# A change to a kernel

A Trainium2 kernel in Tile. Each change is traced through the code before it is run; then its result is given, and at the end why.

## The inputs

From the reference program:

~~~python
D_MODEL = 2048
BATCH = 1
SEQ = 128
DEPTH = 2
DEC_BATCH = 1
DEC_SEQ = 512
PAST_LEN = 256
GRID_W = 64
HEAD_DIM = 128
Q_BLOCK = 128
WINDOW = 128
ROPE_THETA = 10000.0
EPS = 1e-6
NEG_INF = -1e30
N_EVEN = (DEPTH + 1) // 2
N_ODD = DEPTH // 2
MIX_W = D_MODEL
HALF_W = MIX_W // 2
A_HEADS = HALF_W // HEAD_DIM
A_KV = A_HEADS // 4
A_GROUP = A_HEADS // A_KV
A_W = A_HEADS * HEAD_DIM
A_KV_W = A_KV * HEAD_DIM
B_W = HALF_W
C_HEADS = HALF_W // (2 * HEAD_DIM)
C_V_DIM = 2 * HEAD_DIM
C_QK_W = 2 * C_HEADS * HEAD_DIM
C_W = C_HEADS * C_V_DIM
D_HEADS = HALF_W // HEAD_DIM
D_KV = D_HEADS // 4
D_GROUP = D_HEADS // D_KV
D_W = D_HEADS * HEAD_DIM
D_KV_W = D_KV * HEAD_DIM
EVEN_SPLIT = (A_W, A_KV_W, A_KV_W, A_W, B_W, B_W, B_W, B_W)
ODD_SPLIT = (C_QK_W, C_QK_W, C_W, C_W, D_W, D_KV_W, D_KV_W, D_W)
EVEN_IN = sum(EVEN_SPLIT)
ODD_IN = sum(ODD_SPLIT)
kernel_name = 'hybrid_diffusion_prefix_trunk_step'
~~~

The reference program's inputs, by name, type and shape:

~~~text
x_prompt: float32 [1, 128, 2048]
x_sample: float32 [1, 512, 2048]
cache_a_k: float32 [1, 1, 2, 256, 128]
cache_a_v: float32 [1, 1, 2, 256, 128]
cache_c_k: float32 [1, 1, 2, 4, 256, 128]
cache_c_v: float32 [1, 1, 4, 256, 256]
cache_d_k: float32 [1, 1, 2, 256, 128]
cache_d_v: float32 [1, 1, 2, 256, 128]
c: float32 [1, 2048]
c_ctx: float32 [2048]
norm_g: float32 [2, 2048]
ada_w: float32 [2, 2048, 6144]
ada_b: float32 [2, 6144]
ev_w_in: float32 [1, 2048, 6656]
ev_w_out: float32 [1, 2048, 2048]
a_q_norm: float32 [1, 128]
a_k_norm: float32 [1, 128]
a_sink: float32 [1, 8]
b_conv: float32 [1, 3, 1024]
od_w_in: float32 [1, 2048, 6656]
od_w_out: float32 [1, 2048, 2048]
c_q_norm: float32 [1, 128]
c_k_norm: float32 [1, 128]
c_lambda: float32 [1, 4, 128]
c_out_norm: float32 [1, 256]
d_q_norm: float32 [1, 128]
d_k_norm: float32 [1, 128]
~~~

## The kernel

This version passes the check below. Parts that the changes do not touch are left out, as marked.

~~~python
import math
from contextlib import ExitStack
import ml_dtypes
import numpy as np
import concourse.bass as bass
import concourse.tile as tile
from concourse import mybir
from concourse._compat import with_exitstack
F32 = mybir.dt.float32
F32R = mybir.dt.float32r
BF16 = mybir.dt.bfloat16
AF = mybir.ActivationFunctionType
ALU = mybir.AluOpType
AX = mybir.AxisListType
PSUM = bass.MemoryType.PSUM
DRAM = bass.MemoryType.DRAM
P = 128
D = 2048
KT = D // P
NS = 512
NP = 128
NT = NS + NP
HALF = NT // 2
CTX = 256
EPS = 1e-6
DONE = object()
LAM_INIT = 0.8 - 0.6 * math.exp(-0.3 * 1)
SCALE = P ** -0.5
SPLIT = slice(NS, NT)
EV = {n: o for n, o in zip(("q", "k", "v", "g", "u", "b", "c", "h"),
                           (0, 1024, 1280, 1536, 2560, 3584, 4608, 5632))}
OD = {n: o for n, o in zip(("cq", "ck", "cv", "cg", "dq", "dk", "dv", "dg"),
                           (0, 1024, 2048, 3072, 4096, 5120, 5376, 5632))}
P_BUFS = 4
W_BUFS = 4
TRANS = [0, 3, 4, 5]
GRACE = 3
RAW_AHEAD = 5
SPLIT_AHEAD = 3
N_FILL0 = 9
N_FILL1 = 13
FILL0 = 0.85
FILL1 = 1.2
FILL2 = 1.0
@with_exitstack
def trunk_kernel(ctx: ExitStack, tc: tile.TileContext, I: dict, O: dict):
    nc = tc.nc
    V, A, PE, G = nc.vector, nc.scalar, nc.tensor, nc.gpsimd
    const = ctx.enter_context(tc.tile_pool(name="const", bufs=1))
    hpool = ctx.enter_context(tc.tile_pool(name="h", bufs=1))
    wpool = ctx.enter_context(tc.tile_pool(name="w", bufs=W_BUFS))
    small = ctx.enter_context(tc.tile_pool(name="small", bufs=4))
    dram = ctx.enter_context(tc.tile_pool(name="scratch", bufs=1, space=DRAM))
    pproj = ctx.enter_context(tc.tile_pool(name="pproj", bufs=1, space=PSUM))
    pS = ctx.enter_context(tc.tile_pool(name="pS", bufs=1, space=PSUM))
    pT = ctx.enter_context(tc.tile_pool(name="pT", bufs=2, space=PSUM))
    def psT():
        return pT.tile([P, 512], F32, tag="T", name="T")
    def load_rows(dst, name):
        nc.sync.dma_start(dst, I[name][0].partition_broadcast(P))
    pools = {}
    def open_pool(name):
        pools[name] = tc.tile_pool(name=name, bufs=1, reuse_waits="tile")
        pools["cur"] = pools[name].__enter__()
    def close(name):
        pools.pop(name).__exit__(None, None, None)
    ident = const.tile([P, P], F32, name="ident")
    half = const.tile([P, 8], F32, name="half")
    V.memset(half, -0.5)
    sT = const.tile([P, KT, 32], F32, name="sT")
    V.memset(sT, 0.0)
    vec = const.tile([P, 160], F32, name="vec")
    open_pool("start")
    sp = pre = pools["cur"]
    rows_a = wpool.tile([P, P], F32, tag="raw", name="rows_a")
# ... lines 76 to 80 left out
    rows_b = wpool.tile([P, P], F32, tag="raw", name="rows_b")
# ... lines 82 to 86 left out
    ada_t = [pre.tile([P, 4096], F32, name=f"ada{i}") for i in range(2)]
    ada_sb = pre.tile([P, 512], F32, name="ada_sb")
    h_t = [pre.tile([P, NT], F32, name=f"ht{i}") for i in range(2)]
    th = wpool.tile([32, P], F32, tag="raw", name="th")
    A.activation(th, rows_a[0:32, :], AF.Tanh, scale=0.5)
    V.scalar_tensor_tensor(out=rows_a[0:32, :], in0=th, scalar=1.0, in1=rows_a[0:32, :],
                           op0=ALU.add, op1=ALU.mult)
# ... lines 94 to 102 left out
    ones = const.tile([P, 32], F32, name="ones")
    V.memset(ones, 1.0)
    mod = [const.tile([P, 48, 2], F32, name=f"mod{l}") for l in range(2)]
    gsc = [const.tile([P, KT, 2], F32, name=f"gsc{l}") for l in range(2)]
    hgt = [const.tile([P, KT, 2], F32, name=f"hgt{l}") for l in range(2)]
    def ada_done(l, cb, h=0, n=4):
        fs = slice(cb * 4 + 2 * h, cb * 4 + 2 * h + n)
        which, k0 = cb // 4, (cb % 4) * 4 + 2 * h
        ks = slice(k0, k0 + n)
        if which == 1:
            V.scalar_tensor_tensor(out=gsc[l][:, ks, :], in0=mod[l][:, fs, :], scalar=1.0,
                                   in1=norm_g[l][:, ks][:, :, None].to_broadcast([P, n, 2]),
                                   op0=ALU.add, op1=ALU.mult)
        elif which == 2:
            V.tensor_scalar(hgt[l][:, ks, :], mod[l][:, fs, :], 0.5, None, ALU.mult)
    def ada_src(l, cb, kt, n):
        return I["ada_w"][l, kt * P:(kt + n) * P, cb * 512:(cb + 1) * 512].rearrange("(k p) n -> p k n", p=P)
    def add_bias(l, cb, red, h=0, n=4):
        fs = slice(cb * 4 + 2 * h, cb * 4 + 2 * h + n)
        V.tensor_tensor(mod[l][:, fs, :], red, ada_b[l][:, fs][:, :, None].to_broadcast([P, n, 2]), op=ALU.add)
    def ada_on_pe(l, cb, h=0, n=4):
# ... lines 124 to 138 left out
        red = small.tile([P, n, 2], F32, tag="red", name="red", bufs=2)
# ... lines 140 to 143 left out
    def ada_on_dve(blocks, tags=("acc0", "acc1", "adaw", "adaw", "adaw", "ada_sb2")):
        wt = tags[2:5]
        bufs = 3 if wt[0] == wt[1] else 1
        for l, cb in blocks:
            ap = pools["cur"]
            acc = [ap.tile([P, 512], F32, tag=tags[c], name=f"acc{c}", bufs=1) for c in range(2)]
            for kt in range(KT):
                w = ap.tile([P, 512], F32, tag=wt[kt % 3], name="adaw", bufs=bufs)
                nc.sync.dma_start(w, ada_src(l, cb, kt, 1).rearrange("p k n -> p (k n)"))
                for c in range(2):
                    if kt == 0:
                        V.tensor_scalar(acc[c], w, sT[:, kt, c:c + 1], None, ALU.mult)
                    else:
                        V.scalar_tensor_tensor(out=acc[c], in0=w, scalar=sT[:, kt, c:c + 1], in1=acc[c],
                                               op0=ALU.mult, op1=ALU.add)
                yield
            s = psT()
            for g in range(4):
                c, h = g // 2, g % 2
                PE.matmul(s[32 * g:32 * g + 32, 0:256], ones, acc[c][:, h * 256:(h + 1) * 256],
                          start=True, stop=True, tile_position=(0, 32 * g))
            sb = ap.tile([P, 256], F32, tag=tags[5], name="ada_sb2", bufs=1)
            A.copy(sb, s[:, 0:256])
            t = psT()
            for j in range(2):
                PE.transpose(t[:, j * P:(j + 1) * P], sb[:, j * P:(j + 1) * P], ident)
            t = t[:, 0:256].rearrange("p (j c h x) -> p h j c x", j=2, c=2, h=2)
            for h in range(2):
                add_bias(l, cb, t[:, h, :, :, 0], h, 2)
            ada_done(l, cb)
            ready.add((l, cb))
            yield
    ready = set()
    def need(l, n, fill):
        while (l, 8 + n // 4) not in ready:
            next(fill)
    def split(hi, lo, x):
        A.activation(hi, x, AF.Copy)
        V.tensor_sub(lo, x, hi)
    hs = {}
    def new_h(k):
        t = hpool.tile([P, 2, NT], F32R, tag=f"h{k}", name=f"h{k}")
        hs[k] = t[:, 0, :], t[:, 1, :]
        return hs[k]
    def load_raw(w_ap, col, qd, js=(0, 4)):
        raw = wpool.tile([P, js[1] - js[0], P], F32, tag="raw", name="raw")
        nc.sync.dma_start(raw, w_ap[(qd * 4 + js[0]) * P:(qd * 4 + js[1]) * P, col:col + P]
                          .rearrange("(k p) n -> p k n", p=P))
        return raw
    def split_w(raw):
        wh = wpool.tile(raw.shape, F32R, tag="wh", name="wh")
        wl = wpool.tile(raw.shape, F32R, tag="wl", name="wl")
        split(wh, wl, raw)
        return wh, wl
    HV = ((0, slice(0, HALF)), (1, slice(HALF, NT)))
    def proj_q(pp, part, qd, pos, halves=HV, alone=False, js=(0, 4)):
        wh, wl = part
        for half_i, sl in halves:
            ps = pp[half_i][:, 0:HALF]
            for j in range(*js):
                hi, lo = hs[qd * 4 + j]
                i = j - js[0]
                PE.matmul(ps, wh[:, i, :], hi[:, sl], start=(j == js[0] if alone else (pos == 0 and j == 0)), stop=False)
                PE.matmul(ps, wh[:, i, :], lo[:, sl], start=False, stop=False)
                PE.matmul(ps, wl[:, i, :], hi[:, sl], start=False, stop=(j == js[1] - 1 if alone else (pos == 3 and j == 3)))
    def new_pp(i):
        if i == 2:
            t = pS.tile([P, 1024], F32, tag="S", name="Sp")
            return t[:, 0:512], t[:, 512:1024]
        return tuple(pproj.tile([P, 512], F32, tag=f"p{h}{i}", name=f"p{h}") for h in "ab")
    prep, attn = [], []
    def advance(queue, n):
        for g in queue[:n]:
            if next(g, DONE) is DONE:
                queue.remove(g)
    def drain(queue):
        while queue:
            advance(queue, 1)
    credit = [0.0]
    def slot(fill=None, rate=0.0):
        advance(prep, len(prep))
        advance(attn, 1)
        credit[0] += rate
        while credit[0] >= 1.0:
            next(fill, None)
            credit[0] -= 1.0
    def run_tiles(jobs, w_ap, make_h, fill=None, rate=0.0, ahead=None, order=(0, 1, 2, 3), before=None,
                  last=None, by_half=False, trans=[], grace=0, cut=None):
        if trans:
            lp = tc.tile_pool(name="lead", bufs=1, side="right")
            lead_pool = lp.__enter__()
            sums = {n: lead_pool.tile([P, NT], F32, name=f"sum{n}") for n in trans}
            held = [n for n in range(2 + len(trans)) if n not in trans]
            leads = [n for m in range(len(held) + 1) for n in trans[m:m + 1] + held[m:m + 1]]
            leads += trans[len(held) + 1:]
        else:
            leads, held, lp = list(range(min(3, len(jobs)))), [], None
        lead = len(leads)
        pps = {n: (sums[n][:, 0:HALF], sums[n][:, HALF:NT]) if n in trans
               else new_pp(1 + held.index(n) if trans else n) for n in leads}
        units = [(pos, qd, js) for pos, qd in enumerate(order) for js in (cut if cut and pos == 3 else [(0, 4)])]
        for ui, (pos, qd, js) in enumerate(units):
            parts = {n: split_w(load_raw(w_ap, jobs[n][0], qd, js)) for n in leads[:W_BUFS]}
            for hv in [HV[:1], HV[1:]] if by_half and pos == 0 else [HV]:
                for k in range(4 * qd + js[0], 4 * qd + js[1]):
                    make_h(k, hv) if by_half else make_h(k)
                for n in leads:
                    if ahead and n == leads[1] and ui + 1 < len(units):
                        ahead(*units[ui + 1][1:])
                    if n not in parts:
                        parts[n] = split_w(load_raw(w_ap, jobs[n][0], qd, js))
                    if n in trans:
                        pp = new_pp(0)
                        proj_q(pp, parts[n], qd, pos, alone=True, js=js)
                        for i, sl in HV:
                            if ui == 0:
                                A.copy(pps[n][i], pp[i][:, 0:HALF])
                            else:
                                V.tensor_add(pps[n][i], pps[n][i], pp[i][:, 0:HALF])
                    else:
                        proj_q(pps[n], parts[n], qd, pos, hv, js=js)
                    advance(attn, 1)
        quarters = [(col, qd) for col, _ in jobs[lead:] for qd in range(4)]
        raws, parts = {}, {}
        def run_ahead(t):
            for i in range(len(raws), min(t + RAW_AHEAD, len(quarters))):
                raws[i] = load_raw(w_ap, *quarters[i])
                j = len(parts)
                if j < t + SPLIT_AHEAD and j <= i:
                    parts[j] = split_w(raws[j])
            for j in range(len(parts), min(t + SPLIT_AHEAD, len(quarters))):
                parts[j] = split_w(raws[j])
        def begin(fn, pp):
            g = fn(pp)
            if g is not None:
                prep.append(g)
                advance(prep, 1)
        def settle():
            while pending:
                n = pending.pop(0)
                drain(prep)
                if before:
                    before(n)
                begin(jobs[n][1], pps[n])
            drain(prep)
        pending = list(range(lead))
        run_ahead(0)
        t = 0
        if before:
            settle()
        else:
            n = pending.pop(0)
            begin(jobs[n][1], pps[n])
        for i in range(lead, len(jobs)):
            fn = jobs[i][1]
            pp = new_pp((i - lead) % 2)
            split_last = last is not None and i == len(jobs) - 1
            for qd in range(4):
                proj_q(pp, parts[t], qd, qd, HV[:1] if split_last else HV)
                if before and qd == 0:
                    before(i)
                t += 1
                run_ahead(t)
                if pending and not prep:
                    n = pending.pop(0)
                    begin(jobs[n][1], pps[n])
                slot(fill, rate)
            if split_last:
                first = last(pp, 0)
                next(first)
                for qd in range(4):
                    proj_q(pp, parts[t - 4 + qd], qd, qd, HV[1:])
                    next(first, None)
                for _ in last(pp, 1):
                    pass
                return
            drain(prep)
            if i >= lead + grace and pending:
                settle()
            if lp and not pending and not prep:
                lp.__exit__(None, None, None)
                lp = None
            begin(fn, pp)
    def stage(ap, pp):
        s = ap.tile([P, NT], F32, tag="stg", name="stg", bufs=2)
        for i, sl in HV:
            A.copy(s[:, sl], pp[i][:, 0:HALF])
        return s
    def to_rows(src, sample):
        t = psT()
        for i, b in enumerate(range(4) if sample else (4,)):
            PE.transpose(t[:, i * P:(i + 1) * P], src(b), ident)
        return t if sample else t[:, 0:P]
    def cols_of(t):
        return lambda b: t[:, b * P:(b + 1) * P]
    def gate(ap, pp, dst):
        t = ap.tile([P, NT], F32, tag="stg", name="gt_t", bufs=2)
        for i, sl in HV:
            A.activation(t[:, sl], pp[i][:, 0:HALF], AF.Tanh, scale=0.5)
            V.scalar_tensor_tensor(out=dst[:, sl], in0=t[:, sl], scalar=1.0, in1=pp[i][:, 0:HALF],
                                   op0=ALU.add, op1=ALU.mult)
    def k_gen(ap, pp, tag, src, gain, new_out):
        raw = ap.tile([P, 2, P], F32, tag="ctxk", name="ctxk", bufs=1)
        nc.sync.dma_start(raw, src.rearrange("(c p) d -> p c d", p=P))
        x = stage(ap, pp)
        yield
        ss = small.tile([P, 5], F32, tag="ss", name="ss")
        kg = ap.tile([P, 5, P], F32, tag="rp", name="kg", bufs=3)
        junk = ap.tile([P, P], F32, tag="junk", name="junk", bufs=1)
        for sample in (True, False):
            t = to_rows(cols_of(x), sample)
            for i, b in enumerate(range(4) if sample else (4,)):
                A.activation(junk, t[:, i * P:(i + 1) * P], AF.Square, accum_out=ss[:, b:b + 1])
            if sample:
                V.tensor_mul(kg[:, 0:4, :], t.rearrange("p (b f) -> p b f", b=4),
                             gain[:, None, :].to_broadcast([P, 4, P]))
            else:
                V.tensor_mul(kg[:, 4, :], t, gain)
        r = small.tile([P, 5], F32, tag="r", name="r")
        V.tensor_scalar(ss, ss, 1.0 / P, EPS, ALU.mult, ALU.add)
        G.tensor_tensor(r, ss, half[:, 0:5], op=ALU.pow)
        V.tensor_mul(kg, kg, r[:, :, None].to_broadcast([P, 5, P]))
        nc.gpsimd.dma_start(new_out, kg[:, 4, :])
        m1 = ap.tile([P, 4, P], F32, tag="rp", name="m1", bufs=3)
        m2 = ap.tile([P, 4, P], F32, tag="rp", name="m2", bufs=3)
        x = kg[:, 0:4, :].rearrange("p b (a h f) -> p (b a) h f", a=2, h=2)
        y = m1.rearrange("p b (a h f) -> p (b a) h f", a=2, h=2)
        z = m2.rearrange("p b (a h f) -> p (b a) h f", a=2, h=2)
        V.tensor_mul(y, x, cosR[:, :, None, :].to_broadcast([P, 8, 2, 32]))
        V.scalar_tensor_tensor(out=z[:, :, 0, :], in0=x[:, :, 1, :], scalar=-1.0, in1=sinR,
                               op0=ALU.mult, op1=ALU.mult)
        V.tensor_mul(z[:, :, 1, :], x[:, :, 0, :], sinR)
        V.tensor_add(m1, m1, m2)
        yield
        yield
        drain(attn)
        hi, lo = (ap.tile([P, 896], F32R, tag=tag + t, name=tag + t) for t in "hl")
        st[tag] = (hi, lo)
        t = psT()
        for c in range(2):
            PE.transpose(t[:, c * P:(c + 1) * P], raw[:, c, :], ident)
        split(hi[:, 0:CTX], lo[:, 0:CTX], t[:, 0:CTX])
        t = to_rows(lambda b: m1[:, b, :], True)
        split(hi[:, CTX:CTX + NS], lo[:, CTX:CTX + NS], t)
        t = to_rows(lambda b: kg[:, b, :], False)
        split(hi[:, CTX + NS:CTX + NT], lo[:, CTX + NS:CTX + NT], t)
    def q_gen(ap, pp, tag, gain, then=None, wait=True):
        x = ap.tile([P, NT], F32, tag="stg", name="qx", bufs=2)
        sq = ap.tile([P, NT], F32, tag="stg", name="qsq", bufs=2)
# ... lines 393 to 395 left out
        sw = ap.tile([P, NS], F32, tag="rp", name="qsw", bufs=3)
# ... lines 397 to 399 left out
        m = ap.tile([P, NS], F32, tag="rp", name="qm", bufs=3)
# ... lines 401 to 407 left out
        sb = ap.tile([96, 256], F32, tag="qs", name="qs", bufs=1)
# ... lines 409 to 414 left out
        u = small.tile([P, 6], F32, tag="ss", name="u")
# ... lines 416 to 418 left out
        r6 = small.tile([P, 6], F32, tag="r" + tag, name="r" + tag, bufs=1)
        G.tensor_tensor(r6, u, half[:, 0:6], op=ALU.pow)
        r = [r6[:, c:c + 1] for c in (0, 3, 1, 4, 5)]
        hi, lo = (ap.tile([P, NT], F32R, tag=tag + t, name=tag + t) for t in "hl")
# ... lines 423 to 427 left out
    def ctx_v(ap, src, hi, lo, w):
        raw = ap.tile([P, 2, w], F32, tag="ctxv", name="ctxv", bufs=1)
        nc.sync.dma_start(raw, src.rearrange("(c p) d -> p c d", p=P))
        split(hi[:, 0:2, :], lo[:, 0:2, :], raw)
    def v_gen(ap, pp, src, new_out, w=P, j=0, then=None):
        x = stage(ap, pp)
        yield
        if j == 0:
            drain(attn)
            st["v"] = tuple(ap.tile([P, 7, w], F32R, tag=t, name=t) for t in ("vh", "vl"))
            ctx_v(ap, src, *st["v"], w)
        hi, lo = st["v"]
        cols = slice(j * P, (j + 1) * P)
        t = to_rows(cols_of(x), True)
        split(hi[:, 2:6, cols], lo[:, 2:6, cols], t.rearrange("p (b f) -> p b f", b=4))
        t = to_rows(cols_of(x), False)
        vp = ap.tile([P, P], F32, tag="vp", name="vp", bufs=1)
        V.tensor_copy(vp, t)
        split(hi[:, 6, cols], lo[:, 6, cols], vp)
        nc.gpsimd.dma_start(new_out, vp)
        if then:
            attn.append(then())
    def soft(ap, width, s, n, rsc, nsink=None, sink=None):
        nm = small.tile([P, 1], F32, tag="nm", name="nm")
        V.tensor_reduce(nm, s, axis=AX.X, op=ALU.max, negate=True)
        if sink is None:
            V.tensor_scalar(nm, nm, rsc, None, ALU.mult)
        else:
            V.tensor_scalar(nm, nm, rsc, nsink, ALU.mult, ALU.min)
        p = ap.tile([P, width], F32, tag="P", name="p", bufs=P_BUFS)
        l = small.tile([P, 1], F32, tag="l", name="l")
        A.activation(p[:, 0:n], s, AF.Exp, scale=rsc, bias=nm, accum_out=l)
        if sink is not None:
            es = small.tile([P, 1], F32, tag="es", name="es")
            A.activation(es, sink, AF.Exp, bias=nm)
            V.tensor_add(l, l, es)
        rl = small.tile([P, 1], F32, tag="rl", name="rl")
        V.reciprocal(rl, l)
        return p, rl, l
    def pt_group(ap, pieces):
        t = psT()
        n = len(pieces) * P
        for i, p in enumerate(pieces):
            PE.transpose(t[:, i * P:(i + 1) * P], p, ident)
        hi = ap.tile([P, 512], F32R, tag="pth", name="pth", bufs=2)
        lo = ap.tile([P, 512], F32R, tag="ptl", name="ptl", bufs=2)
        split(hi[:, 0:n], lo[:, 0:n], t[:, 0:n])
        return hi, lo
    def scores(q, blk, k, segs, masks=()):
        s = pS.tile([P, 1024], F32, tag="S", name="S")
        bs = slice(blk * P, (blk + 1) * P)
        for dst, k0, n in segs:
            ms = [(m, o) for m, o in masks if dst <= o < dst + n]
            d, ks = s[:, dst:dst + n], slice(k0, k0 + n)
            PE.matmul(d, q[0][:, bs], k[0][:, ks], start=True, stop=False)
            PE.matmul(d, q[0][:, bs], k[1][:, ks], start=False, stop=False)
            PE.matmul(d, q[1][:, bs], k[0][:, ks], start=False, stop=not ms)
            for i, (m, o) in enumerate(ms):
                PE.matmul(s[:, o:o + P], identb, m, start=False, stop=(i == len(ms) - 1))
        return s
    PROMPT_SEGS = [(0, CTX + NS - P, 2 * P)]
    DENSE_SEGS = [(128, 0, 384), (512, 384, 384)]
    def blk_plan(blk, banded):
        if blk == 4:
            return PROMPT_SEGS, (), P, 2 * P, [6]
        if not banded:
            return DENSE_SEGS, (), 128, 896, [0, 1, 2, 3, 4, 5]
        lo_b, hi_b = max(0, blk - 1), min(3, blk + 1)
# ... lines 496 to 503 left out
    def pair_gen(ap, width, k, banded, emit, done, sinks):
        v = st["v"]
        ps, pts, os = {}, {}, {}
        def plan(u):
            return blk_plan(u, banded)
        def groups(u, cs):
            last = len(plan(u)[4])
            for c0 in cs:
                if c0 < last:
                    pts[u, c0] = pt_group(ap, [p[:, c * P:(c + 1) * P] for c in range(c0, min(c0 + 2, last))
                                               for p in ps[u]])
        def weigh(u, cs):
            chunks = plan(u)[4]
            if u not in os:
                os[u] = psT()[:, 0:256]
            for c0 in cs:
                for i in range(c0, min(c0 + 2, len(chunks))):
                    c, js, pt = chunks[i], slice((i - c0) * 256, (i - c0) * 256 + 256), pts[u, c0]
                    PE.matmul(os[u], v[0][:, c, :], pt[0][:, js], start=(i == 0), stop=False)
                    PE.matmul(os[u], v[0][:, c, :], pt[1][:, js], start=False, stop=False)
                    PE.matmul(os[u], v[1][:, c, :], pt[0][:, js], start=False, stop=(i == len(chunks) - 1))
            if max(cs) + 2 >= len(chunks):
                emit(u, os.pop(u))
        def score(u, j):
            segs, masks, lo, hi, _ = plan(u)
            q = st[f"q{j}"]
            s = scores(q, u, k, segs, masks)
            p, rl, _ = soft(ap, width, s[:, lo:hi], hi - lo, q[2][u], *sinks[j])
            V.tensor_scalar(p[:, 0:hi - lo], p[:, 0:hi - lo], rl, None, ALU.mult)
            ps.setdefault(u, []).append(p)
# ... lines 534 to 549 left out
    CS = ((0, slice(0, HALF), slice(0, HALF), 0),
          (1, slice(HALF, NS), slice(0, NS - HALF), 0),
          (1, slice(NS, NT), slice(NS - HALF, HALF), 1))
    TOKS = ((slice(0, NS), 0), (SPLIT, 1))
    band = const.tile([P, 3, P], BF16, name="band")
    mask_lo, mask_hi, identb = (band[:, i, :] for i in range(3))
    tables = const.tile([P, 1536], F32, name="tables")
    cosR, sinR = (tables[:, o:o + 256].rearrange("p (b f) -> p b f", f=32) for o in (0, 256))
    cosT, sinT = tables[:, 512:1024], tables[:, 1024:1536]
    gain_rows = const.tile([P, 3, P], F32, name="gain_rows")
    gains = {n: vec[:, 154 + i:155 + i] for i, n in enumerate(("a_q_norm", "c_q_norm", "d_q_norm"))}
    gains.update({n: gain_rows[:, i, :] for i, n in enumerate(("a_k_norm", "c_k_norm", "d_k_norm"))})
    sink = const.tile([P, 8], F32, name="sink")
    nsink = const.tile([P, 8], F32, name="nsink")
    nlam = const.tile([P, 1], F32, name="nlam")
    ada_rest = [(0, cb) for cb in range(8, 12)] + [(1, cb) for cb in (4, 0, 5, 1, 6, 2, 7, 3, 8, 9, 10, 11)]
    fill0 = ada_on_dve(ada_rest[:N_FILL0], ("acc0", "acc1", "adaw", "adaw", "adaw", "z"))
    fill1 = ada_on_dve(ada_rest[N_FILL0:N_FILL1])
    fill2 = ada_on_dve(ada_rest[N_FILL1:], ("k0h", "k0l", "q0h", "q0l", "q1h", "k1h"))
    ydram = [dram.tile([P, NT], F32, name=f"yd{k}") for k in range(KT)]
    x0dram = [dram.tile([P, 4 * NT + 1], F32, name=f"x0d{g}") for g in range(4)]
    xdram = [dram.tile([P, NT], F32, name=f"xd{k}") for k in range(KT)]
    y = [None] * KT
    st = {}
    def save_y(*ks):
        for k in ks:
            nc.gpsimd.dma_start(ydram[k], y[k])
    def y_maker(tags, width, held=()):
        def make(k):
            if k in held:
                drain(attn)
                t = y[k]
            else:
                t = pools["cur"].tile([P, width], F32, tag=tags[k % len(tags)], name="yin", bufs=4 // len(tags))[:, 0:NT]
                nc.sync.dma_start(t, ydram[k])
            hi, lo = new_h(k)
            split(hi, lo, t)
        return make
    xTm = [sp.tile([P, 4 * NT + 1], F32, name=f"xT{g}") for g in range(4)]
    xT = [t[:, 0:4 * NT].rearrange("p (j t) -> p j t", j=4) for t in xTm]
    rx = sp.tile([P, 5], F32, name="rx")
    rows = tables[:, 0:NT]
    def x_load(b):
        src = I["x_sample"][0, b * P:(b + 1) * P, :] if b < 4 else I["x_prompt"][0]
        ts = []
        for g in range(2):
            ts.append(hpool.tile([P, 1024], F32, tag=f"h{15 - 2 * b - g}", name="xb"))
            nc.sync.dma_start(ts[g], src[:, g * 1024:(g + 1) * 1024])
        return ts
    def x_block(b, ts):
        s4 = small.tile([P, 2], F32, tag="s4", name="s4")
        for g in range(4):
            ta = psT()
            for j in range(4):
                o = g % 2 * 512 + j * P
                PE.transpose(ta[:, j * P:(j + 1) * P], ts[g // 2][:, o:o + P], ident)
            (A.copy if g == 3 else V.tensor_copy)(xT[g][:, :, b * P:(b + 1) * P],
                                                  ta.rearrange("p (j t) -> p j t", j=4))
            if g % 2 == 0:
                junk = pS.tile([P, 1024], F32, tag="S", name="sqj")
                A.activation(junk, ts[g // 2], AF.Square, accum_out=s4[:, g // 2:g // 2 + 1])
        ss = small.tile([P, 1], F32, tag="nm", name="ssx")
        V.tensor_reduce(ss, s4, axis=AX.X, op=ALU.add)
        V.tensor_scalar(ss, ss, 1.0 / D, EPS, ALU.mult, ALU.add)
        G.tensor_tensor(rx[:, b:b + 1], ss, half[:, 0:1], op=ALU.pow)
    def x_rows(bs):
        t = psT()
        for i, b in enumerate(bs):
            PE.matmul(t[:, i * P:(i + 1) * P], rx[:, b:b + 1].to_broadcast([P, P]), ident, start=True, stop=True)
        A.copy(rows[:, bs[0] * P:(bs[-1] + 1) * P], t[:, 0:len(bs) * P])
    def ada_group(g, js):
        for cb in (4 + g, g):
            ada_on_pe(0, cb, js[0] // 2, js[1] - js[0])
        if g == 3 and js[1] == 4:
            for i, n in enumerate(("a_k_norm", "c_k_norm", "d_k_norm")):
                load_rows(gain_rows[:, i, :], n)
            nc.sync.dma_start(band, I["k_band"])
            load_rows(sink, "a_sink")
    xs = [x_load(b) for b in range(5)]
    for b in range(5):
        x_block(b, xs[b])
    ada_on_pe(0, 4)
    x_rows((0, 1, 2, 3))
    x_rows((4,))
    ada_on_pe(0, 0)
    def h0_maker(k):
        x = xT[k // 4][:, k % 4, :]
        t = h_t[k % 2]
        for sl, c in TOKS:
            V.scalar_tensor_tensor(out=t[:, sl], in0=x[:, sl], scalar=gsc[0][:, k, c:c + 1], in1=rows[:, sl],
                                   op0=ALU.mult, op1=ALU.mult)
        hi, lo = new_h(k)
        for sl, c in TOKS:
            A.activation(hi[:, sl], t[:, sl], AF.Identity, bias=mod[0][:, k, c:c + 1])
            V.scalar_tensor_tensor(out=lo[:, sl], in0=t[:, sl], scalar=mod[0][:, k, c:c + 1], in1=hi[:, sl],
                                   op0=ALU.add, op1=ALU.subtract)
        for g in {4: (0,), 8: (1,), 12: (2,), 13: (3,)}.get(k, ()):
            V.tensor_copy(xTm[g][:, 4 * NT:], lo[:, 0:1])
            nc.gpsimd.dma_start(x0dram[g], xTm[g])
        if k == KT - 1:
            nc.sync.dma_start(tables, I["k_tables"])
            close("start")
            V.tensor_scalar(nsink, sink, -1.0, None, ALU.mult)
            open_pool("even")
    def k_job(tag, src, gain, new_out):
        return lambda pp: k_gen(pools["cur"], pp, tag, src, gains[gain], new_out)
    def v_job(src, new_out, *a):
        return lambda pp: v_gen(pools["cur"], pp, src, new_out, *a)
    def q_job(tag, gain, then=None):
        return lambda pp: q_gen(pools["cur"], pp, tag, gains[gain], then)
    def y_pair(i):
        t = pools["cur"].tile([P, 2, NT], F32, tag="y", name="y", bufs=2)
        y[i], y[i + 1] = t[:, 0, :], t[:, 1, :]
        return t
    gated = {}
    def gate_job(i):
        def f(pp):
            if i - i % 2 not in gated:
                gated[i - i % 2] = y_pair(i - i % 2)
            gate(pools["cur"], pp, y[i])
        return f
    def pair_then(width, kk, i, banded, gated):
        def then():
            t = gated[i] if i in gated else y_pair(i)
            def emit(blk, o):
                d, o = t[:, :, blk * P:(blk + 1) * P], o.rearrange("p (j q) -> p j q", j=2)
                if i in gated:
                    V.tensor_mul(d, o, d)
                else:
                    A.copy(d, o)
            def done():
                if i in gated:
                    save_y(i, i + 1)
            sinks = [(nsink[:, j:j + 1], sink[:, j:j + 1]) if banded else () for j in (i, i + 1)]
            return pair_gen(pools["cur"], width, st[kk], banded, emit, done, sinks)
        return then
    def late_gate_job(i, load=False):
        def f(pp):
            ap = pools["cur"]
            if i < 8:
                drain(attn)
            if load and i % 2 == 0:
                y_pair(i)
                for k in (i, i + 1):
                    nc.sync.dma_start(y[k], ydram[k])
            t = ap.tile([P, NT], F32, tag="stg", name="gt_t", bufs=2)
            g = ap.tile([P, NT], F32, tag="rp", name="gg", bufs=3)
            for j, sl in HV:
                A.activation(t[:, sl], pp[j][:, 0:HALF], AF.Tanh, scale=0.5)
                V.scalar_tensor_tensor(out=g[:, sl], in0=t[:, sl], scalar=1.0, in1=pp[j][:, 0:HALF],
                                       op0=ALU.add, op1=ALU.mult)
            V.tensor_mul(y[i], y[i], g)
            if not load:
                save_y(i)
        return f
    def u_job(pp):
        st["u"] = stage(pools["cur"], pp)
    def c_job(i):
        def f(pp):
            ap = pools["cur"]
            z = ap.tile([P, 644], F32, tag="z", name="z", bufs=1)
            for c in (0, 513, 514, 643):
                V.memset(z[:, c:c + 1], 0.0)
            u = st["u"]
            V.tensor_mul(z[:, 1:1 + HALF], pp[0][:, 0:HALF], u[:, 0:HALF])
            V.tensor_mul(z[:, 1 + HALF:1 + NS], pp[1][:, 0:NS - HALF], u[:, HALF:NS])
            V.tensor_mul(z[:, 515:643], pp[1][:, NS - HALF:HALF], u[:, SPLIT])
            t = ap.tile([P, 642], F32, tag="rp", name="cv", bufs=3)
            V.tensor_scalar(t, z[:, 0:642], conv_w[:, 0, i:i + 1], None, ALU.mult)
            for j in (1, 2):
                V.scalar_tensor_tensor(out=t, in0=z[:, j:j + 642], scalar=conv_w[:, j, i:i + 1], in1=t,
                                       op0=ALU.mult, op1=ALU.add)
            st["cv"] = t
        return f
    def b_job(i):
        def f(pp):
            if i % 2 == 0:
                y_pair(8 + i)
            t, d = st["cv"], y[8 + i]
            V.tensor_mul(d[:, 0:HALF], pp[0][:, 0:HALF], t[:, 0:HALF])
            V.tensor_mul(d[:, HALF:NS], pp[1][:, 0:NS - HALF], t[:, HALF:NS])
            V.tensor_mul(d[:, SPLIT], pp[1][:, NS - HALF:HALF], t[:, 514:642])
        return f
    jobs = []
    def b_tiles(i):
        for n, fn in (("u", u_job), ("c", c_job(i)), ("b", b_job(i)), ("h", late_gate_job(8 + i))):
            jobs.append((EV[n] + i * P, fn))
    for i in range(4):
        kv, h = i // 2, 2 * i
        if i % 2 == 0:
            jobs.append((EV["k"] + kv * P, k_job("k0", I["cache_a_k"][0, 0, kv], "a_k_norm", O["new_a_k"][0, 0, kv])))
            jobs.append((EV["v"] + kv * P, v_job(I["cache_a_v"][0, 0, kv], O["new_a_v"][0, 0, kv])))
        jobs.append((EV["q"] + h * P, q_job("q0", "a_q_norm")))
        jobs.append((EV["q"] + (h + 1) * P, q_job("q1", "a_q_norm", pair_then(640, "k0", h, True, gated))))
        b_tiles(i)
        for j in (h, h + 1):
            jobs.append((EV["g"] + j * P, late_gate_job(j) if i else gate_job(j)))
    for i in range(4, 8):
        b_tiles(i)
    u0, c0, b0, h0, g0, g1 = jobs[4:10]
    jobs[0:10] = [u0, jobs[0], jobs[1], g0, jobs[2], jobs[3], g1, c0, b0, h0]
    run_tiles(jobs, I["ev_w_in"][0], h0_maker, fill0, FILL0, ada_group, trans=TRANS, grace=GRACE, cut=((0, 2), (2, 4)))
    drain(prep)
    for _ in fill0:
        pass
    x1 = [None] * KT
    make_y0 = y_maker(("q0h", "q0l", "q1h", "q1l"), NT)
    def y0_maker(k):
        make_y0(k)
        if k == KT - 1:
            close("even")
            open_pool("mid")
            st["acc"] = pools["cur"].tile([P, NT], F32, name="acc")
    def out_load(n):
        st["o", n] = pools["cur"].tile([P, NT], F32, tag="o", name="o", bufs=3)
        nc.sync.dma_start(st["o", n], x0dram[n // 4][:, n % 4 * NT:(n % 4 + 1) * NT])
    def out_before(n):
        if n == 0:
            out_load(0)
        if n + 1 < KT:
            out_load(n + 1)
    def out_sum(n, pp, cs):
        if x1[n] is None:
            x1[n] = pools["cur"].tile([P, NT], F32, name=f"x1_{n}")
        for i, dsl, ssl, c in cs:
            V.scalar_tensor_tensor(out=x1[n][:, dsl], in0=pp[i][:, ssl], scalar=hgt[0][:, n, c:c + 1],
                                   in1=st["o", n][:, dsl], op0=ALU.mult, op1=ALU.add)
    def out_job(n):
        def f(pp):
            mp, acc = pools["cur"], st["acc"]
            need(0, n, fill0)
            out_sum(n, pp, CS)
            nc.gpsimd.dma_start(xdram[n], x1[n])
            if n == 0:
                A.activation(acc, x1[n], AF.Square)
            else:
                sq = mp.tile([P, NT], F32, tag="sq", name="sq", bufs=1)
                A.activation(sq, x1[n], AF.Square)
                V.tensor_add(acc, acc, sq)
        return f
    def out_last(pp, h):
        n, mp, sl = KT - 1, pools["cur"], HV[h][1]
        out_sum(n, pp, CS[:1] if h == 0 else CS[1:])
        if h == 0:
            st["sq"] = mp.tile([P, NT], F32, tag="sq", name="sq", bufs=1)
            st["rbc"] = mp.tile([P, NT], F32, name="rbc")
        A.activation(st["sq"][:, sl], x1[n][:, sl], AF.Square)
        yield
        starts = [HALF * h, HALF * h + P, HALF * (h + 1) - P]
        tot = psT()
        ss = small.tile([P, 3], F32, tag="ss", name="ss1")
        r = small.tile([P, 3], F32, tag="r", name="r1")
        for i, s in enumerate((st["acc"], st["sq"])):
            for b, o in enumerate(starts):
                PE.matmul(tot[:, 4 * i + b:4 * i + b + 1], s[:, o:o + P], ones[:, 0:1], start=True, stop=True)
            if i == 0:
                V.tensor_scalar(ss, tot[:, 0:3], 1.0 / D, EPS, ALU.mult, ALU.add)
            else:
                V.scalar_tensor_tensor(out=ss, in0=tot[:, 4:7], scalar=1.0 / D, in1=ss, op0=ALU.mult, op1=ALU.add)
        G.tensor_tensor(r, ss, half[:, 0:3], op=ALU.pow)
        yield
        rt = psT()
        for b, (o, w) in enumerate(((0, P), (P, P), (2 * P, HALF - 2 * P))):
            PE.matmul(rt[:, o:o + w], r[:, b:b + 1].to_broadcast([P, P]), ident[:, P - w:P], start=True, stop=True)
        A.copy(st["rbc"][:, sl], rt[:, 0:HALF])
        if h == 1:
            nc.gpsimd.dma_start(xdram[n], x1[n])
    run_tiles([(n * P, out_job(n)) for n in range(KT)], I["ev_w_out"][0], y0_maker, fill1, FILL1,
              before=out_before, last=out_last)
    for _ in fill1:
        pass
    def h1_maker(k, hv):
        if len(hv) == 2 or hv[0][0] == 0:
            new_h(k)
            st["ht", k] = pools["cur"].tile([P, NT], F32, tag=f"ht{k % 4}", name="ht", bufs=1)
        t = st["ht", k]
        hi, lo = hs[k]
        toks = TOKS if len(hv) == 2 else (((0, slice(0, HALF), 0, 0),), CS[1:])[hv[0][0]]
        for sl, c in [(x[-3], x[-1]) if len(x) == 4 else x for x in toks]:
            V.scalar_tensor_tensor(out=t[:, sl], in0=x1[k][:, sl], scalar=gsc[1][:, k, c:c + 1],
                                   in1=st["rbc"][:, sl], op0=ALU.mult, op1=ALU.mult)
            A.activation(t[:, sl], t[:, sl], AF.Identity, bias=mod[1][:, k, c:c + 1])
        al = slice(hv[0][1].start, hv[-1][1].stop)
        split(hi[:, al], lo[:, al], t[:, al])
        if k == KT - 1:
            close("mid")
            open_pool("odd")
            odd_start()
    def odd_start():
        ap = pools["cur"]
        lam4 = ap.tile([P, 4, P], F32, tag="rp", name="lam4", bufs=3)
        nc.sync.dma_start(lam4, I["c_lambda"][0].rearrange("a d -> (a d)").partition_broadcast(P)
                          .rearrange("p (a d) -> p a d", a=4))
        lp = ap.tile([P, 2, P], F32, tag="rp", name="lp", bufs=3)
        V.tensor_mul(lp, lam4[:, 0:4:2, :], lam4[:, 1:4:2, :])
        ls = small.tile([P, 2], F32, tag="ls", name="ls", bufs=1)
        V.tensor_reduce(ls, lp, axis=AX.X, op=ALU.add)
        le = small.tile([P, 2], F32, tag="le", name="le", bufs=1)
# ... lines 848 to 850 left out
        con = ap.tile([P, 2 * P], F32, name="con")
# ... lines 852 to 854 left out
    def diff_then(h):
        def then():
            return diff_gen(pools["cur"], h, gated.get(2 * h))
        return then
    def diff_gen(ap, h, gt):
        v = st["v"]
        t = y_pair(2 * h) if gt is None else gt
        ps, pts, ons, rls = {}, {}, {}, {}
        maps = []
        def score(u, m):
            segs, masks, lo, hi, _ = blk_plan(u, False)
            n = hi - lo
            q = st[f"q{m}"]
# ... lines 868 to 873 left out
            w = small.tile([P, 1], F32, tag="w", name="w")
# ... lines 875 to 878 left out
        def groups(u):
            n = len(blk_plan(u, False)[4])
            pts[u] = [pt_group(ap, [ps[u][:, i * P:(i + 1) * P] for i in range(c0, min(c0 + 4, n))])
                      for c0 in range(0, n, 4)]
        def weigh(u):
            chunks = blk_plan(u, False)[4]
            last = len(chunks) - 1
            o = psT()[:, 0:256]
            for i, c in enumerate(chunks):
                ph, pl = (x[:, (i % 4) * P:(i % 4) * P + P] for x in pts[u][i // 4])
                PE.matmul(o, ph, v[0][:, c, :], start=(i == 0), stop=False)
                PE.matmul(o, ph, v[1][:, c, :], start=False, stop=False)
                PE.matmul(o, pl, v[0][:, c, :], start=False, stop=(i == last))
            on = ap.tile([P, 256], F32, tag="on", name="on", bufs=2)
            V.tensor_scalar(on, o, rls[u], None, ALU.mult)
            ssq = small.tile([P, 1], F32, tag="ssq", name="ssq")
            junk = ap.tile([P, 256], F32, tag="junk2", name="junk2")
            A.activation(junk, on, AF.Square, accum_out=ssq)
            V.tensor_scalar(ssq, ssq, 1.0 / 256, EPS, ALU.mult, ALU.add)
            rn = small.tile([P, 1], F32, tag="rn", name="rn")
# ... lines 899 to 901 left out
        def out(u):
            x = psT()
            for j in range(2):
                PE.transpose(x[:, j * P:(j + 1) * P], ons[u][:, j * P:(j + 1) * P], ident)
            d, x = t[:, :, u * P:(u + 1) * P], x[:, 0:256].rearrange("p (j q) -> p j q", j=2)
            if gt is None:
                A.copy(d, x)
            else:
                V.tensor_mul(d, x, d)
# ... lines 911 to 927 left out
    jobs = []
# ... lines 929 to 942 left out
    for n in range(4):
# ... lines 944 to 947 left out
        jobs.append((OD["dq"] + h * P, q_job("q0", "d_q_norm")))
        jobs.append((OD["dq"] + (h + 1) * P, q_job("q1", "d_q_norm", pair_then(768, f"k{kv}", 8 + h, False, gated))))
        for j in range(2):
            jobs.append((OD["dg"] + (h + 2 + j) * P, gate_job(10 + h + j)) if n < 3 else
                        (OD["cg"] + heads[0] * 256 + j * P, late_gate_job(2 * heads[0] + j, True)))
    run_tiles(jobs, I["od_w_in"][0], h1_maker, by_half=True)
    drain(prep)
    advance(attn, 1)
    fp = pools["cur"]
    def fin_load(n):
        st["xr", n] = fp.tile([P, NT], F32, tag="stg", name="xr", bufs=2)
        nc.sync.dma_start(st["xr", n], xdram[n])
    def fin_sum(n, pp, cs):
        xr = st["xr", n]
        for i, dsl, ssl, c in cs:
            V.scalar_tensor_tensor(out=xr[:, dsl], in0=pp[i][:, ssl], scalar=hgt[1][:, n, c:c + 1],
                                   in1=xr[:, dsl], op0=ALU.mult, op1=ALU.add)
    def fin_job(n):
        def f(pp):
            fin_load(n)
            need(1, n, fill2)
            fin_sum(n, pp, CS)
            xr = st["xr", n]
            yield
            ot = fp.tile([P, 5, P], F32, tag="rp", name="ot", bufs=3)
            A.copy(ot[:, 0:4, :], to_rows(cols_of(xr), True).rearrange("p (b f) -> p b f", b=4))
            A.copy(ot[:, 4, :], to_rows(cols_of(xr), False))
            nc.gpsimd.dma_start(O["y_sample"][0, :, n * P:(n + 1) * P].rearrange("(b p) d -> p b d", p=P), ot[:, 0:4, :])
            nc.gpsimd.dma_start(O["y_prompt"][0, :, n * P:(n + 1) * P], ot[:, 4, :])
        return f
    def fin_last(pp, h):
        n = KT - 1
        if h == 0:
            fin_load(n)
            st["ot"] = fp.tile([P, 5, P], F32, tag="rp", name="ot", bufs=3)
# ... lines 983 to 992 left out
        if h == 1:
            V.tensor_copy(ot[:, 4, :], t[:, 2 * P:3 * P])
            nc.scalar.dma_start(O["y_prompt"][0, :, n * P:(n + 1) * P], ot[:, 4, :])
    run_tiles([(n * P, fin_job(n)) for n in range(KT)], I["od_w_out"][0],
              y_maker(("P",), 768, (6, 7, 14, 15)), fill2, FILL2, order=(0, 2, 1, 3), last=fin_last)
    close("odd")
_INS = ["x_prompt", "x_sample", "cache_a_k", "cache_a_v", "cache_c_k", "cache_c_v", "cache_d_k", "cache_d_v",
        "c", "c_ctx", "norm_g", "ada_w", "ada_b", "ev_w_in", "ev_w_out", "a_q_norm", "a_k_norm", "a_sink",
        "b_conv", "od_w_in", "od_w_out", "c_q_norm", "c_k_norm", "c_lambda", "c_out_norm", "d_q_norm", "d_k_norm"]
_OUTS = {"y_prompt": (1, 128, 2048), "y_sample": (1, 512, 2048),
# ... lines 1003 to 1009 left out
    def rows(a):
        return np.ascontiguousarray(a.astype(np.float32).reshape(4, P, 2, 32).transpose(1, 0, 2, 3).reshape(P, 256))
    def cols(a, sign):
        a = a.astype(np.float32)
        return np.ascontiguousarray(np.stack([sign * a, a], axis=2).reshape(NS, P).T)
# ... lines 1015 to 1019 left out
def kernel(**inputs):
    import concourse.bacc as _bacc
    from concourse.bass_utils import run_bass_kernel_spmd as _run
    nc = _bacc.Bacc("TRN2", target_bir_lowering=False, num_devices=1, dynamic_dma_scratch_size=8192)
    arrays, I, O = {}, {}, {}
    data = {n: np.ascontiguousarray(inputs[n]) for n in _INS}
    data.update(_shape_constants())
    for name, a in data.items():
        arrays[f"in_{name}"] = a
        I[name] = nc.dram_tensor(f"in_{name}", a.shape, mybir.dt.from_np(a.dtype), kind="ExternalInput").ap()
    for name, shape in _OUTS.items():
        O[name] = nc.dram_tensor(f"out_{name}", shape, F32, kind="ExternalOutput").ap()
# ... lines 1032 to 1036 left out
~~~

## The check

Each version is built for the chip and then run in the instruction-level simulator with its race detector on. The run must end, and the outputs must be finite and agree with the reference within bounds. A version can fail by a data race, a semaphore race, a deadlock, NaN or inf, wrong values, a read of memory that it has not written, or a refusal by the build. The simulator fills memory that was never written with NaN and refuses most reads of bytes that still belong to an earlier tile. Tile gives a tile its slot at its first write; tiles of one tag take their slots in the order in which the code first writes them, while other ready work may be reordered; a deadlock over slots is found when the kernel is built.

## Change 1, to the kernel above

~~~diff
--- before.py
+++ after.py
@@ -228,7 +228,7 @@
             next(fill, None)
             credit[0] -= 1.0
     def run_tiles(jobs, w_ap, make_h, fill=None, rate=0.0, ahead=None, order=(0, 1, 2, 3), before=None,
-                  last=None, by_half=False, trans=[], grace=0, cut=None):
+                  last=None, by_half=False, trans=[], grace=0, cut=None, summed=None, led=None):
         if trans:
             lp = tc.tile_pool(name="lead", bufs=1, side="right")
             lead_pool = lp.__enter__()
@@ -260,9 +260,13 @@
                                 A.copy(pps[n][i], pp[i][:, 0:HALF])
                             else:
                                 V.tensor_add(pps[n][i], pps[n][i], pp[i][:, 0:HALF])
+                        if summed:
+                            summed(ui, n, pps[n])
                     else:
                         proj_q(pps[n], parts[n], qd, pos, hv, js=js)
                     advance(attn, 1)
+        if led:
+            led()
         quarters = [(col, qd) for col, _ in jobs[lead:] for qd in range(4)]
         raws, parts = {}, {}
         def run_ahead(t):
@@ -643,14 +647,17 @@
             A.activation(hi[:, sl], t[:, sl], AF.Identity, bias=mod[0][:, k, c:c + 1])
             V.scalar_tensor_tensor(out=lo[:, sl], in0=t[:, sl], scalar=mod[0][:, k, c:c + 1], in1=hi[:, sl],
                                    op0=ALU.add, op1=ALU.subtract)
-        for g in {4: (0,), 8: (1,), 12: (2,), 13: (3,)}.get(k, ()):
-            V.tensor_copy(xTm[g][:, 4 * NT:], lo[:, 0:1])
-            nc.gpsimd.dma_start(x0dram[g], xTm[g])
         if k == KT - 1:
             nc.sync.dma_start(tables, I["k_tables"])
-            close("start")
             V.tensor_scalar(nsink, sink, -1.0, None, ALU.mult)
-            open_pool("even")
+    def keep(ui, n, pp):
+        g = {(4, 0): 0, (4, 4): 1, (5, 0): 2, (5, 4): 3}.get((ui, n))
+        if g is not None:
+            V.tensor_copy(xTm[g][:, 4 * NT:], pp[1][:, 0:1])
+            nc.gpsimd.dma_start(x0dram[g], xTm[g])
+    def even_start():
+        close("start")
+        open_pool("even")
     def k_job(tag, src, gain, new_out):
         return lambda pp: k_gen(pools["cur"], pp, tag, src, gains[gain], new_out)
     def v_job(src, new_out, *a):
@@ -748,7 +755,8 @@
         b_tiles(i)
     u0, c0, b0, h0, g0, g1 = jobs[4:10]
     jobs[0:10] = [u0, jobs[0], jobs[1], g0, jobs[2], jobs[3], g1, c0, b0, h0]
-    run_tiles(jobs, I["ev_w_in"][0], h0_maker, fill0, FILL0, ada_group, trans=TRANS, grace=GRACE, cut=((0, 2), (2, 4)))
+    run_tiles(jobs, I["ev_w_in"][0], h0_maker, fill0, FILL0, ada_group, trans=TRANS, grace=GRACE, cut=((0, 2), (2, 4)),
+              summed=keep, led=even_start)
     drain(prep)
     for _ in fill0:
         pass
~~~

### Trace

**1. The diff by hunk.**
- Signature: `run_tiles` gains `summed=None, led=None`. No memory is touched.
- Lead loop: after the copy or add into `pps[n]` of a transferred job, `summed(ui, n, pps[n])` is called. After the whole lead loop, `led()` is called once.
- `h0_maker`: the table `{4: (0,), 8: (1,), 12: (2,), 13: (3,)}` goes, with its tag write into `xTm[g][:, 4 * NT:]` and its DMA `x0dram[g] <- xTm[g]`. `close("start")` and `open_pool("even")` leave the `k == KT - 1` branch.
- New `keep(ui, n, pp)`: a one-column copy from `pp[1]` into `xTm[g]`, then the same DMA, for four keys `(ui, n)`.
- New `even_start()`: closes "start" and opens "even".
- Call site: passes `summed=keep, led=even_start` to the first `run_tiles`.

**2. Which jobs lead, and in what order?** `TRANS = [0, 3, 4, 5]`, so `trans` is non-empty and `sums` has tiles for 0, 3, 4, 5. `held = [n for n in range(2 + 4) if n not in trans]` gives [1, 2]. `leads` is built for m = 0, 1, 2: m=0 gives 0, 1; m=1 gives 3, 2; m=2 gives 4. Then `trans[3:]` adds 5. So `leads` = [0, 1, 3, 2, 4, 5]. Jobs 0 and 4 are both in `trans`, so `summed` is reached with n = 0 and n = 4 in every unit. The second members of the keys in `keep` are possible values.

**3. Which values does `ui` take?** The list is `units = [(pos, qd, js) for pos, qd in enumerate(order) for js in (cut if cut and pos == 3 else [(0, 4)])]`. The call gives no `order`, so it is (0, 1, 2, 3). The call gives `cut=((0, 2), (2, 4))`, used only at pos 3.
- ui 0: (0, 0, (0, 4))
- ui 1: (1, 1, (0, 4))
- ui 2: (2, 2, (0, 4))
- ui 3: (3, 3, (0, 2))
- ui 4: (3, 3, (2, 4))

That is three whole quarters and two halves, five units. `enumerate(units)` yields 0 to 4. The last pass is ui 4, and no pass has ui 5.

**4. `keep` run by hand.** The dictionary is `{(4, 0): 0, (4, 4): 1, (5, 0): 2, (5, 4): 3}`.
- First trip, ui 0, n 0: `.get` returns None, nothing is issued.
- Middle trip, ui 2, n 4: None again.
- ui 4, n 0: g = 0, so `xTm[0]` is marked and `x0dram[0]` is written.
- ui 4, n 3: None.
- ui 4, n 4: g = 1, so `x0dram[1]` is written.
- ui 4, n 5: None. The lead loop ends here.

The keys (5, 0) and (5, 4) are never met. Nothing is issued for g = 2 or g = 3. Does another call of `run_tiles` pass `keep`? The w_out, od_w_in and od_w_out calls pass no `summed`, and their `trans` is empty, so the call inside `if n in trans` is not reached there either.

**5. Who else writes `x0dram[2]` and `x0dram[3]`?** They are `dram.tile([P, 4 * NT + 1], F32, name=f"x0d{g}")`, scratch tiles without initial contents. In the code before the change the only printed writer was `nc.gpsimd.dma_start(x0dram[g], xTm[g])` in `h0_maker`, which the diff deletes for all four g. In the new code it is the line in `keep`, reached for g = 0 and 1 only. The omitted lines shown as untouched lie elsewhere, and the old writer served all four groups by itself. So two DRAM scratch tiles have no writer.

**6. Are they read?** `out_load(n)` issues `nc.sync.dma_start(st["o", n], x0dram[n // 4][:, n % 4 * NT:(n % 4 + 1) * NT])`. The second `run_tiles` has 16 jobs and `before=out_before`; `out_before` loads 0 at n = 0 and n + 1 each time.
- n = 0: `x0dram[0]` columns 0 to 639, written.
- n = 7: `x0dram[1]` columns 1920 to 2559, written.
- n = 8: `x0dram[2]` columns 0 to 639, never written.
- n = 15: `x0dram[3]` columns 1920 to 2559, never written.

Eight loads read memory that nothing wrote. No condition guards them. The values go to `out_sum` as `in1`, into `x1[n]`, `acc` and both final outputs, so they matter beyond the load itself.

**7. Does the other part of the move stand?** The "start" pool now stays open until after the lead loop. `keep` writes `xTm[0]` and `xTm[1]` at ui 4, which are "start" tiles; `close("start")` comes only in `led()`, after that. `ada_group` uses `ahead` only while `ui + 1 < len(units)`, so not in the last unit. `begin` of the first lead job uses `pools["cur"]`, and it comes after `led()`, so "even" is current. This closes: no tile is requested from the wrong pool between.

**8. Operand check of the new copy.** `pp` is `pps[n]`, the pair `(sums[n][:, 0:HALF], sums[n][:, HALF:NT])`; `pp[1][:, 0:1]` is SBUF [128, 1] F32. It is written by `A.copy` at ui 0 and by `V.tensor_add` through ui 4 before `summed` runs. The target is the last column, 2560, of a 2561-column tile, and a VectorE copy there is legal. The column that the marker fills is never read by `out_load`, whose last column is 2559, so its value is of no importance. The DMA follows the marker through a real overlap in `xTm[g]`, and Tile orders it. For g = 0 and 1 the contents 0 to 2559 are intact `xT`, since `h0_maker` only reads it.

**9. Reuse after the close.** `xTm[2]` and `xTm[3]` are last read by `h0_maker` at k = 8 to 15. Their space passes to "even" with releases that depend on all accessors. No race arises here; their contents are simply lost unsaved. `nsink` and `tables` live in `const`, so their use does not depend on the pool close.

**10. Weighing.** The certain fault is the missing store of groups 2 and 3: `ui` stops at 4, while two keys need 5. It holds on every schedule. The read of `x0dram[2]` at n = 8 meets bytes never written, either when a tile with no writer is used or when the load is run. NaN in `x1[8]` onwards would be its consequence, so it ranks below the read itself. No race, deadlock or space fault was found ahead of it. The forecast is a failure by reading memory that was never written.

Verdict before the run: it reads memory that it has not written, or goes out of bounds (chance of passing: 3 in 100).

### Result

The version produced NaN or inf.

~~~text
NonfiniteError: x0d2_146 has 81920 nan elements, 100%
~~~

## Trying a fix

Steps 3 to 6 found this fault: `ui` stops at 4, so both keys with 5 are dead. The message's `x0d2` is `x0dram[2]`, and 81920 is 128 × 640, the slice that `out_load(8)` reads, all NaN. Four reachable keys must supply all four stores.

~~~diff
--- before.py
+++ after.py
@@ -652,5 +652,5 @@
             V.tensor_scalar(nsink, sink, -1.0, None, ALU.mult)
     def keep(ui, n, pp):
-        g = {(4, 0): 0, (4, 4): 1, (5, 0): 2, (5, 4): 3}.get((ui, n))
+        g = {(3, 0): 0, (3, 4): 1, (4, 0): 2, (4, 4): 3}.get((ui, n))
         if g is not None:
             V.tensor_copy(xTm[g][:, 4 * NT:], pp[1][:, 0:1])
~~~

Units 3 and 4 both meet jobs 0 and 4, so each group is stored once, before `led()` closes "start". `xT` is only read after its transposes, and the marker touches column 2560 alone, so any of these moments saves intact data. No tile or byte is added. The remaining risk is the later release of "start" for "even", but the stores wait only on lead sums, which need no "even" tile, so no cycle is expected. Chance of passing: 93 in 100.

The patched version passed the check.

The run confirms that all four groups are now stored and that no second fault shows; the patched version was not run on a chip. The patch cures the fault and keeps the move to `keep` and `led()`, but groups 0 and 1 are stored one unit earlier than the change set out. "the stores wait only on lead sums" is false: each also waits for the copies that fill `xTm[g]`, which need no "even" tile either.

## Why change 1 failed

The rule comes from the code: each tile of `x0dram` that `out_load` reads needs a store that really runs, and in `keep` that means a key whose unit the call yields and whose job is one of `trans`. Before the change the table in `h0_maker` used k = 4, 8, 12 and 13, all below `KT` = 16, so every group was stored. A chip would be harmed too: the residual in `x1[8]` to `x1[15]` would be whatever the scratch DRAM held (not run).

The trace in hindsight. The trace reached the real cause in steps 3 to 6, and the passing run of the patched version, which differs only in the four keys, bears it out. Step 10 missed only the class: it forecast "a failure by reading memory that was never written", while the result's class is NaN or inf, reported for the bytes of `x0dram[2]` that the load reads. The result also settles step 10's doubt whether the build or the load meets the fault first: no build refusal came.

To carry over. When stores are moved from a loop over k to a callback keyed by unit index and job, list the index values the loop really yields, cuts included, and match each key; then check that every scratch tile read later still has a store.
